# A change to a kernel

A Trainium2 kernel in raw Bass. Each change is traced through the code before it is run; then its result is given, and at the end why.

## The inputs

From the reference program:

~~~python
D_MODEL = 1024
BATCH = 1
SEQ = 512
DEPTH = 4
N_MIXERS = 4
EPS = 1e-6
CONV_WIDTH = 1024
CONV_K = 3
FOX_HEADS = 8
FOX_HEAD_DIM = 128
FOX_WIDTH = FOX_HEADS * FOX_HEAD_DIM
Q_BLOCK = 128
GDN_HEADS = 8
GDN_HEAD_DIM = 128
GDN_WIDTH = GDN_HEADS * GDN_HEAD_DIM
GDN_CONV_K = 4
GDN_CHUNK = 64
SWA_HEADS = 16
SWA_KV_HEADS = 4
SWA_GROUP = SWA_HEADS // SWA_KV_HEADS
SWA_HEAD_DIM = 64
SWA_WIDTH = SWA_HEADS * SWA_HEAD_DIM
SWA_KV_WIDTH = SWA_KV_HEADS * SWA_HEAD_DIM
WINDOW = 128
ROPE_THETA = 10000.0
N_CONV_LAYERS = (DEPTH + 3) // 4
N_FOX_LAYERS = (DEPTH + 2) // 4
N_GDN_LAYERS = (DEPTH + 1) // 4
N_SWA_LAYERS = DEPTH // 4
DEPTH_2 = 1
N_MEM = 256
SB_HEADS = 8
SB_HEAD_DIM = 64
SB_WIDTH = SB_HEADS * SB_HEAD_DIM
ML_HEADS = 4
ML_HEAD_DIM = 128
ML_WIDTH = ML_HEADS * ML_HEAD_DIM
ML_CONV = 4
ML_CHUNK = 128
XA_HEADS = 4
XA_HEAD_DIM = 128
XA_WIDTH = XA_HEADS * XA_HEAD_DIM
N_BRANCH = 3
D_FF = 2816
FF_CONV = 3
IN_TOTAL = sum(IN_SIZES)
_drawn_inputs = setup_inputs
def setup_inputs(seed=0):
    out = dict(first_inputs(seed))
    for name, value in second_inputs(seed + 1).items():
        if name != "x":
            out[name + "_2"] = value
    return out
def setup_inputs(seed=0):
    import zlib
    import numpy as np
    out = dict(_drawn_inputs(seed))
    spreads = {}
    factors = {'swa_sinks': 8.0,
     'g_mix_2': 4.313,
     'ml_conv_b_2': 64.0,
     'ml_b_i_2': 200.0,
     'ml_g_out_2': 34.358,
     'g_mem_2': 8.0,
     'xa_g_q_2': 8.0,
     'xa_g_k_2': 8.0,
     'g_ffn_2': 13.55,
     'ff_conv_b_2': 27.482}
    for name, (base, spread) in spreads.items():
        noise = np.random.default_rng([zlib.crc32(name.encode()), seed]).standard_normal(out[name].shape)
        drawn = base * np.exp(spread * noise) if base else spread * noise
        out[name] = __import__('jax').numpy.asarray(drawn.astype(out[name].dtype))
    for name, factor in factors.items():
        out[name] = (out[name] * factor).astype(out[name].dtype)
    return out
~~~

## The kernel

This version passes the check below. Parts that the changes do not touch are left out, as marked.

~~~python
from contextlib import ExitStack
import numpy as np
import concourse.bass as bass
from concourse import mybir
P = 128
T = 512
D = 1024
NT = T // P
ND = D // P
MEM = 256
FOX_H = GDN_H = 8
ML_H = XA_H = 4
SWA_H, SWA_KV = 16, 4
SB_H = 8
HD = 64
# ... lines 16 to 18 left out
NEG = -1e30
KU = 8
RAW, SPLIT, BANKS = 3, 3, 3
def stream():
    units, tiles = [], {}
    def tile(weight, i, kc, cols, operand, tokens=T, k0=0, tag=None):
        tiles[tag or (weight, i)] = len(tiles)
        for k in range(0, kc, KU):
            n = min(KU, kc - k)
            units.append((weight, i, k0 + k, n, cols, operand, tokens, k == 0, k + n == kc, len(tiles) - 1))
# ... lines 29 to 32 left out
        for part in (1, 2, 0, 3):
# ... lines 34 to 37 left out
        for part in range(4):
# ... lines 39 to 43 left out
        for part in range(4):
# ... lines 45 to 57 left out
        for part in range(4):
            tile("w_ml", part * ML_H + h, ND, P, "xw4")
    for j in range(SB_H // 2):
        for part in range(3):
# ... lines 62 to 81 left out
UNITS, TILES = stream()
LAST_UNIT = {u[9]: n for n, u in enumerate(UNITS)}
WEIGHTS = {u[0]: None for u in UNITS}
# ... lines 85 to 89 left out
for _n, _k in COL_NAMES:
    COL[_n] = sum(k for _, k in COL_NAMES[:len(COL)])
NCOL = sum(k for _, k in COL_NAMES)
ROW_NAMES = ["fox_b_f", "gdn_a_log", "gdn_dt_bias", "ml_b_i_2", "ml_b_f_2"]
SM = {"fox": 0, "swa": 32, "xa": 48}
SCORES = {"fox": 0, "swa": 32, "xa": 64}
SCALED = {"fox": 0, "swa": 32, "xa": 40}
# ... lines 97 to 103 stand in the diff
    m = {"ident": p == f, "ones": p >= 0 * f, "mean_d": (p >= 0 * f) / D, "mean_h": (p >= 0 * f) / P,
         "upper_incl": f >= p, "upper": f > p, "neg_lower_incl": -1.0 * (f <= p), "neg_ones": -1.0 * (p >= 0 * f),
         "causal_add": np.where(f <= p, 0, NEG), "window_add": np.where(f > p, 0, NEG)}
    half = HD // 2
    rot = np.zeros((P, P))
    for o in range(P):
        lo = o % HD < half
        rot[o + half if lo else o - half, o] = -1.0 if lo else 1.0
    m["rot"] = rot
# ... lines 113 to 126 stand in the diff
    freq = (np.float32(10000.0) ** (-np.arange(half, dtype=np.float32) / np.float32(half))).astype(np.float32)
    return np.ascontiguousarray(freq[np.arange(P) % half][:, None])
def block_program(nc, a, out):
    f32, f32r, i32 = mybir.dt.float32, mybir.dt.float32r, mybir.dt.int32
    ALU, ACT, AX = mybir.AluOpType, mybir.ActivationFunctionType, mybir.AxisListType
    mult, add, sub, mx, mn = ALU.mult, ALU.add, ALU.subtract, ALU.max, ALU.min
    with ExitStack() as ctx:
        def sb(name, shape, dt=f32):
            return ctx.enter_context(nc.sbuf_tensor(name, shape, dt))
        sems = {}
        def s(name):
            if name not in sems:
                sems[name] = ctx.enter_context(nc.semaphore(name))
            return sems[name]
        x = sb("x", [P, ND, T])
        xw_hi, xw_lo = sb("xw_hi", [P, ND, T], f32r), sb("xw_lo", [P, ND, T], f32r)
        y_hi, y_lo = sb("y_hi", [P, 8, T], f32r), sb("y_lo", [P, 8, T], f32r)
        with nc.sbuf_tensor("spare", [P, 8, T], f32) as spare:
# ... lines 145 to 147 left out
        w_hi, w_lo = sb("w_hi", [P, SPLIT, KU * P], f32r), sb("w_lo", [P, SPLIT, KU * P], f32r)
        rstd = sb("rstd", [P, T])
        cols, mats = sb("cols", [P, NCOL]), sb("mats", [P, len(MATS), P])
        rows = sb("rows", [8, len(ROW_NAMES)])
# ... lines 152 to 155 left out
        ps_lin = ctx.enter_context(nc.psum_tensor("ps_lin", [P, BANKS, T], f32))
        ps_att = ctx.enter_context(nc.psum_tensor("ps_att", [P, 4, T], f32))
        ps_aux = ctx.enter_context(nc.psum_tensor("ps_aux", [P, T], f32))
        operands = {"y": (y_hi, y_lo), "merged": (xw_hi, xw_lo), "u": (y_hi, y_lo)}
        def carve():
            at = [0]
# ... lines 162 to 174 left out
        def mat(name):
            return mats[:, MAT[name], :]
# ... lines 177 to 181 left out
        def blk(ap, i, n=1):
            return ap[:, i * P:(i + n) * P]
# ... lines 184 to 187 left out
        TWO_PI = [2 * np.pi, 6.28125, float(np.float32(0.0019350051879882812)), 2 * np.pi - 6.28125 - 0.0019350051879882812]
        PI_F = float(np.nextafter(np.float32(np.pi), np.float32(0)))
# ... lines 190 to 192 left out
        A = carve()
        conv = dict(c=A(T), u=A(2 + T), t=A(T), b=A(T), z=A(T), s=A(T))
        A = carve()
        fox = dict(q=A(2, T), k=A(2, T), v=A(2, T), z=A(2, T), L=A(NT, T), PT=A(NT, T), cb=A(T), vt=A(NT, P),
                   c=A(T), ab=A(T), r1=A(T), ones=A(T), st=A(3, NT))
        A = carve()
        gdn = dict(q=A(2, T), k=A(2, T), v=A(2, T), z=A(2, T), kb=A(T), qd=A(2, T), DT=A(T), LT=A(T), Tm=A(T), U=A(T),
                   QK=A(T), eG=A(2, T), kd=A(T), beta=A(T), g=A(T), u=A(3 + T), t=A(T), n=A(T),
                   S=A(P), cols=A(4, NT, 8), ea=A(1))
        gdn.update(be=gdn["kb"], el=gdn["qd"][:, 0, :], r1=gdn["DT"], r2=gdn["LT"], r3=gdn["kd"], ones=gdn["QK"],
                   nwT=gdn["LT"], vn=gdn["Tm"], X=[None] + [spare[:, i, :] for i in range(6)], kbg=spare[:, 6, :], vb=spare[:, 7, :])
        mem_sq = arena[:, 0:ND * MEM]
        A = carve()
        swa = dict(k=A(4, T), v=A(2, T), cos=A(T), sin=A(T), q=A(T), qr=A(T), z=A(3, T), L=[A(NT, 2 * P) for _ in range(3)],
                   PT=A(2, 2 * NT - 1, P), st=A(8, NT), s2=v_tmp[:])
        swa["L"].append(sq[:, 1:3, :].rearrange("p a (b c) -> p (a b) c", b=2))
        A = carve()
        mk = A(2 * ND, MEM)
        memx = spare[:, 4:8, :].rearrange("p a (c t) -> p (a c) t", t=MEM)
        kv_end = 2 * ND * MEM
        mem_k, mem_v = mk[:, 0:XA_H, :], mk[:, XA_H:2 * XA_H, :]
        A = carve()
# ... lines 215 to 217 left out
        ml.update(g=ml["t2"], ones=ml["rn"], r1=ml["den"])
        A = carve()
# ... lines 220 to 224 left out
        A = carve()
# ... lines 226 to 228 left out
        A = carve()
        ff = dict(v=A(2 + T), g=A(2 + T), tv=A(T), tg=A(2, T), s=A(2, T))
        A = carve()
        A(2 * XA_H * MEM)
        xf = A(ND, T)
        def tile_of(weight, i):
            return TILES[(weight, i)]
        def bank_read(t):
            return s(f"evacuated{t % BANKS}")
# ... lines 238 to 243 stand in the diff
        block = ctx.enter_context(nc.Block())
        @block.sync
        def _(sp):
            def weights(n):
                w, i, k0, kc, c = UNITS[n][:5]
                sp.dma_start(raw[:, n % RAW, 0:kc * c], a[w][i][:, k0 * c:(k0 + kc) * c]).then_inc(s(f"w_raw{n % RAW}"), 16)
            for m in range(ND):
# ... lines 251 to 253 left out
                if m in (0, 1, 3):
                    weights((m + 1) // 2)
            sp.dma_start(mats[:].rearrange("p a b -> p (a b)"), a["mats"]).then_inc(s("mats_in"), 16)
            sp.dma_start(rows[:], a["rows"]).then_inc(s("small_in"), 16)
            sp.dma_start(freq[:], a["freq"]).then_inc(s("small_in"), 16)
            sp.dma_start(sinks[:], a["sinks"]).then_inc(s("small_in"), 16)
            for n in range(RAW, len(UNITS)):
                sp.wait_ge(s("w_split"), n - RAW + 1)
                weights(n)
            for m in range(ND):
                sp.wait_ge(bank_read(TILES[("down", 2, m)]), reads(TILES[("down", 2, m)]))
# ... lines 265 to 267 left out
        def _(pool):
            pool.memset(v_tmp[:, 0:P], 1.0 / D).then_inc(s("mean_set"), 1)
            for n, (w, i, k0, kc, c, _, _, _, _, t) in enumerate(UNITS):
                pool.wait_ge(s(f"w_raw{n % RAW}"), 16 * (n // RAW + 1))
                if n >= SPLIT:
                    pool.wait_ge(s("unit_done"), n - SPLIT + 1)
                pool.tensor_scalar(w_hi[:, n % SPLIT, 0:kc * c], raw[:, n % RAW, 0:kc * c], 1.0, 0.0, mult, add).then_inc(s("w_rounded"), 1)
        @block.vector
        def _(dve):
# ... lines 277 to 280 left out
            def step(ins):
                ins.then_inc(s("dve_step"), 1)
                dve.wait_ge(s("dve_step"), made("dve_step"))
            def tt(o, p, q, op):
                return dve.tensor_tensor(o, p, q, op)
            def ts(o, p, a1, op0, a2=None, op1=None):
                return dve.tensor_scalar(o, p, a1, a2, op0, op1) if op1 else dve.tensor_scalar(o, p, a1, None, op0)
# ... lines 288 to 290 left out
            def subtract(n):
                kc, c = UNITS[n][3], UNITS[n][4]
                dve.wait_ge(s("w_rounded"), n + 1)
                tt(w_lo[:, n % SPLIT, 0:kc * c], raw[:, n % RAW, 0:kc * c], w_hi[:, n % SPLIT, 0:kc * c].bitcast(f32), sub).then_inc(s("w_split"), 1)
                lo_done[0] = n + 1
            def weights(t):
                while lo_done[0] < min(LAST_UNIT[t] + SPLIT, len(UNITS)):
                    subtract(lo_done[0])
            def take(t, ahead=True):
# ... lines 300 to 302 left out
                dve.wait_ge(s("unit_done"), LAST_UNIT[t] + 1)
                return ps_lin[:, t % BANKS, :], f"evacuated{t % BANKS}"
            def evac(t, dst, n=P, tokens=T, scale=None, ahead=True):
                ps, freed = take(t, ahead)
                tt(dst, ps[0:n, 0:tokens], (rstd if scale is None else scale)[0:n, 0:tokens], mult).then_inc(s(freed), 1)
                dve.wait_ge(s(freed), reads(t))
# ... lines 309 to 312 left out
            def normed(m, norm):
                name, base = NORM_COL[norm]
                ts(xw_hi[:, m, :], x[:, m, :], col(name, base + m), mult).then_inc(s("x_ready"), 1)
# ... lines 316 to 318 left out
            def add_square(k, m):
                if k and m:
                    dve.wait_ge(s("sq_ready"), ND * k + m + 1)
                    tt(sq[:, 0, :], sq[:, 0, :], sq[:, 1 + m % 2, :], add).then_inc(s("sq_added"), 1)
                    dve.wait_ge(s("sq_added"), made("sq_added"))
            def residual(tiles, norm, beside=None):
                for m in range(ND):
                    ps, freed = take(tiles[m])
                    tt(x[:, m, :], x[:, m, :], ps, add).then_inc(s(freed), 1)
                    dve.wait_ge(s(freed), reads(tiles[m]))
# ... lines 329 to 380 left out
            for r in range(FOX_H + 1):
# ... lines 382 to 384 left out
                if h >= 0:
                    st = F["st"]
                    dve.wait_ge(s("fox_cb"), h + 1)
                    for i in range(NT):
# ... lines 389 to 394 left out
                        ts(st[:, 0, i:i + 1], st[:, 0, i:i + 1], -1.0, mult).then_inc(s("sm_max"), 1)
# ... lines 396 to 398 left out
                if h >= 0:
                    for i in range(NT):
# ... lines 401 to 403 left out
                        ts(F["L"][:, i, 0:n], F["L"][:, i, 0:n], st[:, 2, i:i + 1], mult).then_inc(s("sm_p"), 1)
# ... lines 405 to 430 left out
            ts(F["r2"][R8, :], F["r2"][R8, :], row("gdn_dt_bias", 8), add).then_inc(s("softplus_in"), 1)
# ... lines 432 to 435 left out
            for c in range(NT):
                dve.tensor_tensor_scan(blk(F["g"][R8, :], c), blk(F["ones"][R8, :], c), blk(F["r2"][R8, :], c), 0.0, mult, add).then_inc(s("gdn_cumsum"), 1)
# ... lines 438 to 440 left out
            ts(F["r2"][R8, :], F["g"][R8, :], -1.0, mult).then_inc(s("rows_ready"), 1)
# ... lines 442 to 445 left out
            def gdn_tile(r, part):
# ... lines 447 to 461 left out
                for k in range(3):
                    yield
                    tap = stt(F["t"], F["u"][:, k:k + T], col("gdn_w_conv", k * 24 + j), F["t"], mult, add)
# ... lines 465 to 469 left out
                weights(t)
                yield
                if part:
                    dve.wait_ge(s("gdn_rn"), 2 * r + part)
                    dst = F["qkv"[part - 1]][:, r % 2, :]
# ... lines 475 to 482 stand in the diff
                dve.wait_ge(s("gdn_bcG"), h + 1)
                for c in range(NT):
                    stt(blk(F["DT"], c), blk(ps_att[:, 2, :], c), F["cols"][:, 3, c, h:h + 1], mat("before"), add, mn).then_inc(s("gdn_diff"), 1)
                dve.wait_ge(s("gdn_diff"), NT * (h + 1))
            def gdn_head(h, fill):
# ... lines 488 to 492 left out
                fill(GDN_FILL["tok"])
                dve.wait_ge(s("gdn_tok"), 2 * h + 1)
                step(tt(chunks(F["kbg"]), chunks(ps_att[:, 1, :]), column(1, h), mult))
                tt(chunks(F["kd"]), chunks(ps_att[:, 1, :]), column(2, h), mult).then_inc(s("gdn_kd"), 1)
                dve.wait_ge(s("gdn_tok"), 2 * h + 2)
                tt(chunks(F["vb"]), chunks(ps_att[:, 2, :]), column(0, h), mult).then_inc(s("gdn_vb"), 1)
                dve.wait_ge(s("gdn_vb"), h + 1)
                fill(GDN_FILL["squares"])
                fill(GDN_FILL["A"])
                if h:
                    gdn_out_scale(h - 1)
# ... lines 504 to 529 stand in the diff
                            if h:
                                gdn_out_gate(h - 1)
                        fill(1)
                fill(1)
                for c in range(NT):
                    dve.wait_ge(s("gdn_vn"), NT * h + c + 1)
                    dve.tensor_copy(blk(F["vn"], c), blk(ps_att[:, 1, :], c)).then_inc(s("gdn_vn_out"), 1)
                    dve.wait_ge(s("gdn_vn_out"), made("gdn_vn_out"))
                    if c < NT - 1:
                        dve.wait_ge(s("gdn_S"), (NT - 1) * h + c + 1)
                        if c == 0:
                            dve.tensor_copy(F["S"], ps_aux[:, 0:P]).then_inc(s("gdn_state"), 1)
                        else:
                            stt(F["S"], F["S"], F["eG"][:, h % 2, (c + 1) * P - 1:(c + 1) * P], ps_aux[:, 0:P], mult, add).then_inc(s("gdn_state"), 1)
# ... lines 544 to 555 left out
            for r in range(GDN_H + 1):
                done = 0
# ... lines 558 to 577 left out
            def mem_normed(m):
                if m == 0:
                    dve.wait_ge(s("mem_sq"), 4)
                    for n in (4, 2, 1):
                        tt(mem_sq[:, 0:n * MEM], mem_sq[:, 0:n * MEM], mem_sq[:, n * MEM:2 * n * MEM], add).then_inc(s("mem_added"), 1)
# ... lines 583 to 585 left out
            def swa_angles():
# ... lines 587 to 598 left out
                ts(rr, ang, PI_F, mn, -PI_F, mx).then_inc(s("swa_angle"), 1)
# ... lines 600 to 605 left out
            residual([tile_of("gdn_w_out", m) for m in range(ND)], 3, beside)
# ... lines 607 to 613 left out
            for kt in range(2):
                evac(tile_of("swa_w_in", 8 + kt), F["q"], )
                for g in range(2):
# ... lines 617 to 619 left out
                    tt(F["k"][:, 2 * kt + g, :], F["k"][:, 2 * kt + g, :], F["qr"], add).then_inc(s("swa_k"), 1)
# ... lines 621 to 628 left out
            def swa_query(j):
                ps, _ = take(tile_of("swa_w_in", j))
# ... lines 631 to 909 left out
        def _(act):
# ... lines 911 to 917 left out
            def activation(o, i, func, **k):
                if func in table and table[func] != loaded[0]:
                    loaded[0] = table[func]
                    act.preload_act_table_set(loaded[0])
                return act.activation(o, i, func, **k)
# ... lines 923 to 926 left out
            def step(ins):
                ins.then_inc(s("act_step"), 1)
                act.wait_ge(s("act_step"), made("act_step"))
# ... lines 930 to 947 left out
            def norm(tiles=None):
                k = norm_no[0]
                for m in range(ND):
                    if tiles:
                        act.wait_ge(bank_read(tiles[m]), reads(tiles[m]))
# ... lines 953 to 961 left out
            for j in range(ND):
                act.wait_ge(bank_read(tile_of("conv_w_in", 3 * ND + j)), reads(tile_of("conv_w_in", 3 * ND + j)))
                if j:
                    act.wait_ge(s("y_ready"), j)
# ... lines 966 to 974 left out
            for r in range(FOX_H + 1):
                h = r - 1
                st = F["st"]
                if h >= 0:
                    act.wait_ge(s("fox_bc"), h + 1)
                    activation(F["cb"], ps_aux[:], ACT.Copy).then_inc(s("fox_cb"), 1)
# ... lines 981 to 987 left out
                    activation(F["vt"].rearrange("p a b -> p (a b)"), ps_aux[:], ACT.Copy).then_inc(s("v_out"), 1)
                    act.wait_ge(s("v_out"), made("v_out"))
                    for j in range(1, NT, 2):
                        act.wait_ge(s("sm_turned"), NT * h + j + 1)
                        activation(F["PT"][:, j, j * P:], ps_att[:, j, j * P:], ACT.Copy).then_inc(s("fox_pt_act"), 1)
                        act.wait_ge(s("fox_pt_act"), made("fox_pt_act"))
                if r < FOX_H:
# ... lines 995 to 1002 stand in the diff
            act.wait_ge(bank_read(tile_of("gdn_w_beta", 0)), reads(tile_of("gdn_w_beta", 0)))
            activation(F["r1"][R8, :], F["r1"][R8, :], ACT.Tanh, scale=0.5).then_inc(s("gdn_tanh"), 1)
            act.wait_ge(s("gdn_tanh"), made("gdn_tanh"))
# ... lines 1006 to 1015 left out
            for c in range(NT):
                activation(blk(F["el"][R8, :], c), blk(F["g"][R8, :], c), ACT.Exp, scale=-1.0, bias=F["g"][R8, (c + 1) * P - 1:(c + 1) * P]).then_inc(s("gdn_eg"), 1)
# ... lines 1018 to 1039 left out
            def gdn_decay(h):
# ... lines 1041 to 1044 left out
                activation(F["DT"], F["DT"], ACT.Exp).then_inc(s("gdn_decay"), 1)
            def gdn_head(h, fill):
                gdn_decay(h)
                fill(GDN_FILL["tok"])
                if h:
                    gdn_rms(h - 1)
                fill(GDN_FILL["squares"])
                use(ACT.Silu)
                t = tile_of("gdn_w_in", 24 + h)
                act.wait_ge(bank_read(t), reads(t))
                activation(F["z"][:, h % 2, :], F["z"][:, h % 2, :], ACT.Silu).then_inc(s("z_silu"), 1)
# ... lines 1056 to 1069 stand in the diff
                activation(F["nwT"], ps_att[:, 2, :], ACT.Copy, scale=-1.0).then_inc(s("gdn_nw"), 1)
                fill(1)
                for c in range(NT - 1):
                    fill(1)
                act.wait_ge(s("gdn_out"), h + 1)
                if h:
                    act.wait_ge(s("y_ready"), 2 * ND + h)
                activation(v_tmp[:], ps_att[:, 0, :], ACT.Copy).then_inc(s("gdn_o"), 1)
# ... lines 1078 to 1085 left out
            for r in range(GDN_H + 1):
                done = 0
# ... lines 1088 to 1109 left out
            norm([tile_of("gdn_w_out", m) for m in range(ND)])
# ... lines 1111 to 1113 left out
            activation(F["cos"], F["cos"], ACT.Sin, scale=-1.0, bias=float(np.pi / 2)).then_inc(s("swa_sin"), 1)
            act.wait_ge(s("swa_sin"), made("swa_sin"))
            activation(F["sin"], F["sin"], ACT.Sin).then_inc(s("swa_sin"), 1)
            for vt in range(2):
                act.wait_ge(s("v_turned"), VT["swa"] + vt + 1)
                activation(F["v"][:, vt, :], ps_aux[:], ACT.Copy).then_inc(s("swa_v"), 1)
            def swa_raw(j):
                t = tile_of("swa_w_in", j)
                act.wait_ge(s("swa_qcos"), j + 1)
                activation(F["qr"], ps_lin[:, t % BANKS, :], ACT.Copy).then_inc(bank_read(t), 1)
            def swa_silu(j):
                use(ACT.Silu)
                act.wait_ge(bank_read(tile_of("swa_w_in", 12 + j)), reads(tile_of("swa_w_in", 12 + j)))
                activation(F["z"][:, j % 3, :], F["z"][:, j % 3, :], ACT.Silu).then_inc(s("z_silu"), 1)
            def swa_turned(j):
                if j:
                    act.wait_ge(s("sm_out"), 8 + j)
                for half in range(2):
                    for pairs in range(2):
                        act.wait_ge(s("sm_turned"), SCORES["swa"] + 2 * (2 * j + half) + pairs + 1)
                        b0, nb = (0, 3) if pairs == 0 else (3, 4)
                        activation(F["PT"][:, half, b0:b0 + nb, :].rearrange("p b c -> p (b c)"), ps_att[:, 2 * half + pairs, 0:nb * P], ACT.Copy).then_inc(s("swa_pt"), 1)
# ... lines 1136 to 1174 left out
            for r in range(ML_H + 1):
                h = r - 1
                for part in range(4):
# ... lines 1178 to 1204 left out
                    if r < ML_H:
# ... lines 1206 to 1210 left out
                        elif part == 3:
                            act.wait_ge(bank_read(t), reads(t))
# ... lines 1213 to 1215 left out
            def sb_logs(n):
                L, t = F["L"][n % 2], F["W"][n % 4]
                for b in range(NT):
                    act.wait_ge(s("sb_z"), NT * n + b + 1)
                    activation(L[:, OFF[b]:OFF[b] + T - b * P], ps_att[:, b, b * P:], ACT.Copy, scale=HD ** -0.5).then_inc(s("sb_L"), 1)
# ... lines 1221 to 1235 left out
            def xa_square(h):
                act.wait_ge(bank_read(tile_of("w_xa", h)), reads(tile_of("w_xa", h)))
# ... lines 1238 to 1243 left out
            def gate(n):
                act.wait_ge(bank_read(tile_of("w_gate", n)), reads(tile_of("w_gate", n)))
# ... lines 1246 to 1269 left out
        def _(pe):
            waited = {}
            def need(name, n):
                if n > waited.get(name, 0):
                    pe.wait_ge(s(name), n)
                    waited[name] = n
            at = [0, 0]
            y_layer = {"conv_w_out": 0, "fox_w_out": 1, "gdn_w_out": 2, "swa_w_out": 3}
            def project(chunks):
                for _ in range(chunks):
                    n, k = at
                    weight, i, k0, kc, c, operand, tokens, first, last, t = UNITS[n]
# ... lines 1282 to 1289 left out
                    elif operand == "mem":
                        need("mem_ready", kk + 1)
                        hi, lo = (z[:, (kk % 2) * MEM:(kk % 2 + 1) * MEM] for z in y_at(8 + kk // 2))
                    else:
                        base = {"w_ml_out_2": 4, "w_xa_out_2": 8}.get(operand, 0)
                        ready = {"w_sb_out_2": ("sb_y", kk + 1), "w_ml_out_2": ("ml_y", kk + 1), "w_xa_out_2": ("xa_y", kk + 1),
                                 "merged": ("merged", kk + 1), "u": ("u_ready", kk + 1)}.get(operand)
                        need(*(ready or ("y_ready", ND * y_layer[weight] + kk + 1)))
                        hi, lo = y_at((base + kk) % 12)
                    wh, wl = w_hi[:, slot, k * c:(k + 1) * c], w_lo[:, slot, k * c:(k + 1) * c]
                    o = ps_lin[0:c, bank, 0:tokens]
                    pe.matmul(o, wh, hi, start=first and k == 0, stop=False)
                    pe.matmul(o, wh, lo, start=False, stop=False)
                    ins = pe.matmul(o, wl, hi, start=False, stop=last and k == kc - 1)
# ... lines 1304 to 1327 stand in the diff
                    while at[0] < len(UNITS) and UNITS[at[0]][9] == t:
                        project(1)
            aux_reader = [("rstd_ready", 1)]
# ... lines 1331 to 1333 left out
            def mm(o, l, r, start=True, stop=True):
                return pe.matmul(o, l, r, start=start, stop=stop)
            def tr(o, i, n=P):
                return pe.transpose(o, i, mat("ident")[0:n, 0:n])
            def spread(o, rws, n, h):
                return mm(o, mat("ident")[0:n, h:h + 1].to_broadcast([n, P]), rws[0:n, :])
            def sum_squares(k):
                pe.wait_ge(*aux("rstd_ready", k + 1))
                pe.wait_ge(s("sq_added"), (ND - 1) * k)
                mm(ps_aux[:], mat("mean_d"), sq[:, 0, :]).then_inc(s("ss_done"), 1)
# ... lines 1344 to 1348 left out
            def first_tile(t, k):
                need("w_split", t + 1)
                need("xw_ready", k + 1)
                wh, wl = w_hi[:, t, k * P:(k + 1) * P], w_lo[:, t, k * P:(k + 1) * P]
# ... lines 1353 to 1355 left out
                if k == ND - 1:
                    last.then_inc(s("unit_done"), 1)
# ... lines 1358 to 1372 left out
            for r in range(FOX_H + 1):
# ... lines 1374 to 1377 left out
                if h >= 0:
# ... lines 1379 to 1381 left out
                    pe.wait_ge(bank_read(tile_of("fox_w_in", h)), reads(tile_of("fox_w_in", h)))
                    pe.wait_ge(bank_read(tile_of("fox_w_in", 8 + h)), reads(tile_of("fox_w_in", 8 + h)))
                    pe.wait_ge(s("fox_pt_dve"), 2 * h)
                    pe.wait_ge(s("fox_pt_act"), 2 * h)
                    for i in range(NT):
                        mm(ps_att[:, i, 0:(i + 1) * P], blk(F["q"][:, b, :], i), F["k"][:, b, 0:(i + 1) * P]).then_inc(s("sm_scores"), 1)
                if r < FOX_H:
                    tile()
                if h >= 0:
                    pe.wait_ge(bank_read(tile_of("fox_w_in", 16 + h)), reads(tile_of("fox_w_in", 16 + h)))
# ... lines 1392 to 1419 left out
            EARLY = 2 * ND - 1
# ... lines 1421 to 1428 left out
            def gdn_tile(r, part):
                if part in (1, 2):
                    pe.wait_ge(s("gdn_sq"), 2 * r + part)
                    pe.wait_ge(*aux("gdn_rn", 2 * r + part))
                    mm(ps_aux[:], mat("ones"), sq[:, 1, :]).then_inc(s("gdn_ss"), 1)
            def four(o, l, r, start=True, stop=True):
                for c in range(NT):
                    last = mm(blk(o, c), l(c), r(c), start, stop)
                return last
# ... lines 1438 to 1442 left out
            def gdn_head(h, fill):
                q_, k_, v_ = (F[n][:, h % 2, :] for n in "qkv")
                X, Y, Z, V = (ps_att[:, i, :] for i in range(4))
                B = lambda name: (lambda c: blk(F[name], c))
# ... lines 1447 to 1455 left out
                for c in range(NT):
                    last = tr(blk(Z, c), blk(v_, c))
# ... lines 1458 to 1460 left out
                fill(GDN_FILL["squares"])
                fill(GDN_FILL["A"])
                pe.wait_ge(s("gdn_kb"), h + 1)
                pe.wait_ge(s("gdn_osq"), h)
                four(X, lambda c: blk(k_, c), B("kb")).then_inc(s("gdn_A"), 1)
                pe.wait_ge(s("gdn_kd"), h + 1)
                four(Y, lambda c: blk(k_, c), lambda c: blk(q_, c)).then_inc(s("gdn_A"), 1)
                fill(GDN_FILL["U0"])
# ... lines 1469 to 1487 stand in the diff
                        pe.wait_ge(s("gdn_QK"), h + 1)
                    else:
# ... lines 1490 to 1506 stand in the diff
                        pe.wait_ge(s("gdn_nw"), h + 1)
                        pe.wait_ge(s("gdn_state"), (NT - 1) * h + c)
                        mm(blk(Y, c), blk(F["nwT"], c), F["S"], False, True).then_inc(s("gdn_vn"), 1)
                        mm(blk(X, c), F["S"], blk(F["qd"][:, h % 2, :], c), True, False)
                        if c == 1 and h < GDN_H - 1:
                            spread_decay(h + 1)
                        if c == 2 and h < GDN_H - 1:
                            spread_beta(h + 1)
                    pe.wait_ge(s("gdn_vn_out"), NT * h + c + 1)
                    if c < NT - 1:
                        pe.wait_ge(*aux("gdn_state", (NT - 1) * h + c + 1))
                        mm(ps_aux[:, 0:P], blk(F["kd"], c), blk(F["vn"], c)).then_inc(s("gdn_S"), 1)
                    last = mm(blk(X, c), blk(F["vn"], c), blk(F["QK"], c), not c, True)
# ... lines 1520 to 1526 stand in the diff
                pe.wait_ge(s("gdn_osq"), h + 1)
                mm(ps_aux[:], mat("mean_h"), sq[:, 0, :]).then_inc(s("gdn_oss"), 1)
            for r in range(GDN_H + 1):
                done = [0 if r else EARLY]
                def fill(n, r=r, done=done):
                    for _ in range(n):
                        if r < GDN_H and done[0] < 4 * ND:
# ... lines 1534 to 1539 stand in the diff
                fill(max(0, 4 * ND - done[0]))
                if not r:
# ... lines 1542 to 1548 stand in the diff
            tile(4)
            sum_squares(3)
            F = swa
            for kt in range(2):
                t = tile_of("swa_w_in", 8 + kt)
                pe.wait_ge(bank_read(t), reads(t))
                pe.wait_ge(s("gdn_o"), GDN_H)
                pe.wait_ge(s("gdn_nw"), GDN_H)
                pe.wait_ge(s("swa_k"), 2 * kt)
                for g in range(2):
                    mm(ps_att[:, 2 * g, :], mat(f"dup{g}"), F["q"])
                    mm(ps_att[:, 2 * g + 1, :], mat(f"duprot{g}"), F["q"]).then_inc(s("swa_kdup"), 1)
                tile()
            for vt in range(2):
                pe.wait_ge(bank_read(tile_of("swa_w_in", 10 + vt)), reads(tile_of("swa_w_in", 10 + vt)))
# ... lines 1564 to 1569 left out
            def swa_rotate(j):
                pe.wait_ge(bank_read(tile_of("swa_w_in", j)), reads(tile_of("swa_w_in", j)))
                pe.wait_ge(*aux("swa_q", j + 1))
                mm(ps_aux[:], mat("rot"), F["qr"]).then_inc(s("swa_qrot"), 1)
# ... lines 1574 to 1639 left out
            EARLY = 3
# ... lines 1641 to 1785 left out
def kernel(**inputs):
# ... lines 1787 to 1789 left out
    fox, gdn, win = i["fox_w_in"][0], i["gdn_w_in"][0], i["w_in_2"][0]
    at = np.cumsum([0, 512, 512, 512, 512, 512, 512, 512, 4, 4, 512, 3072])
# ... lines 1792 to 1815 left out
~~~

## The check

Each version is built for the chip and then run in the instruction-level simulator with its race detector on. The run must end, and the outputs must be finite and agree with the reference within bounds. A version can fail by a data race, a semaphore race, a deadlock, NaN or inf, wrong values, a read of memory that it has not written, or a refusal by the build. The simulator fills memory that was never written with NaN and refuses most reads of bytes that still belong to an earlier tile.

## Change 1, to the kernel above

~~~diff
--- before.py
+++ after.py
@@ -97,7 +97,7 @@
 VT = {"fox": 0, "swa": 8, "xa": 10, "ml": 12, "sb": 16}
 MATS = ["ident", "ones", "mean_d", "mean_h", "upper_incl", "upper", "neg_lower_incl", "neg_ones",
         "window_add", "causal_add", "rot"] + [f"dup{g}" for g in range(2)] + [f"duprot{g}" for g in range(2)] \
-    + ["before", "pairs0", "pairs12", "pairs34", "pairs56"]
+    + ["before", "pairs0_ident", "pairs1234", "pairs5"]
 MAT = {n: i for i, n in enumerate(MATS)}
 def constants():
     p, f = np.arange(P)[:, None], np.arange(P)[None, :]
@@ -113,14 +113,14 @@
     for g in range(2):
         dup = 1.0 * (p == g * HD + f % HD)
         m[f"dup{g}"], m[f"duprot{g}"] = dup, dup @ rot
-    m["before"] = np.where(p < f, 0, NEG)
-    m["pairs0"] = 1.0 * (p == f) - 1.0 * ((f % 2 == 1) & (p == f - 1))
+    m["before"] = np.where(p <= f, 0, NEG)
+    q, f = p % HD, np.arange(HD)[None, :]
+    m["pairs0_ident"] = np.concatenate([-1.0 * ((f % 2 == 1) & (q == f - 1)), 1.0 * (q == f)], axis=1)
     def pairs(l):
-        s, j = 1 << l, np.arange(P // 2)[None, :]
-        c = j // s * 2 * s + j % s
-        return 1.0 * (p == c) - 1.0 * ((p // (2 * s) == j // s) & (p % (2 * s) >= s))
-    for l in (1, 3, 5):
-        m[f"pairs{l}{l + 1}"] = np.concatenate([pairs(l), pairs(l + 1)], axis=1)
+        s, j = 1 << l, np.arange(HD // 2)[None, :]
+        return -1.0 * ((q // (2 * s) == j // s) & (q % (2 * s) >= s))
+    m["pairs1234"] = np.concatenate([pairs(l) for l in range(1, 5)], axis=1)
+    m["pairs5"] = np.concatenate([pairs(5), np.zeros((P, P - HD // 2))], axis=1)
     return np.ascontiguousarray(np.stack([m[n].astype(np.float32) for n in MATS], axis=1).reshape(P, -1))
 def inv_freq():
     half = HD // 2
@@ -238,6 +238,7 @@
         def reads(t):
             return t // BANKS + 1
         GDN_FILL = {"tok": 4, "squares": 4, "A": 5, "U0": 3}
+        LAST_FILL = sum(GDN_FILL.values())
         BRANCHES = ("w_sb_out_2", "w_ml_out_2", "w_xa_out_2")
         NORM_COL = [("norm_w", 0), ("norm_w", ND), ("norm_w", 2 * ND), ("norm_w", 3 * ND), ("g_mix_2", 0), ("g_ffn_2", 0)]
         X_IN = [("x_in0", 16), ("x_in1", 16), ("x_in2", 32), ("x_in2", 32), ("x_in3", 32), ("x_in3", 32), ("x_in4", 32), ("x_in4", 32)]
@@ -475,8 +476,8 @@
                     stt(dst, dst, GDN_SCALE if part == 1 else 1.0, F["n"], mult, mult).then_inc(s("gdn_qk"), 1)
             def chunks(ap):
                 return ap.rearrange("p (c t) -> p c t", c=NT)
-            def over_chunks(m):
-                return m.unsqueeze(1).to_broadcast([P, NT, m.shape[1]])
+            def over_chunks(m, n=P):
+                return m.unsqueeze(1).to_broadcast([n, NT, m.shape[1]])
             def column(i, h):
                 return F["cols"][:, i, :, h:h + 1].to_broadcast([P, NT, P])
             def gdn_decay(h):
@@ -504,26 +505,29 @@
                 dve.wait_ge(s("gdn_A"), 2 * h + 1)
                 dve.wait_ge(s("gdn_decay"), h + 1)
                 step(tt(F["LT"], ps_att[:, 0, :], F["DT"], mult))
-                step(tt(chunks(F["LT"]), chunks(F["LT"]), over_chunks(mat("ident")), add))
-                tt(chunks(F["U"]), chunks(F["LT"]), over_chunks(mat("pairs0")), mult).then_inc(s("gdn_U0"), 1)
-                step(tt(chunks(F["DT"]), chunks(F["DT"]), over_chunks(mat("ident")), add))
+                U0 = chunks(F["U"])[:, :, 0:HD]
+                for top in (0, HD):
+                    step(tt(U0[top:top + HD], chunks(F["LT"])[top:top + HD, :, top:top + HD], over_chunks(mat("pairs0_ident")[top:top + HD, 0:HD], HD), mult))
+                tt(U0, U0, over_chunks(mat("pairs0_ident")[:, HD:]), add).then_inc(s("gdn_U0"), 1)
                 dve.wait_ge(s("gdn_A"), 2 * h + 2)
                 tt(F["QK"], ps_att[:, 1, :], F["DT"], mult).then_inc(s("gdn_QK"), 1)
                 fill(GDN_FILL["U0"])
                 fill(1)
                 for l in range(1, 7):
                     d = 1 << l
-                    part = lambda ap, i: ap.rearrange("p (b two d) -> p b two d", two=2, d=d)[:, :, i, :]
-                    X = part(F["X"][l], 0).rearrange("p (c b) d -> p c b d", c=NT)
-                    sign = mat(f"pairs{(l - 1) // 2 * 2 + 1}{(l - 1) // 2 * 2 + 2}")[:, (l - 1) % 2 * HD:(l - 1) % 2 * HD + HD]
+                    part = lambda ap: ap[:, 0:NT * HD].rearrange("p (b two d) -> p b two d", two=2, d=d)[:, :, 0, :]
                     dve.wait_ge(s("gdn_XT"), 6 * h + l)
-                    tt(X, ps_att[:, 2, 0:2 * P].rearrange("p (c b d) -> p c b d", c=NT, d=d),
-                       over_chunks(sign).rearrange("p c (b d) -> p c b d", d=d), mult).then_inc(s("gdn_X"), 1)
+                    if l < 6:
+                        sign = mat("pairs1234")[:, (l - 1) * HD // 2:l * HD // 2] if l < 5 else mat("pairs5")[:, 0:HD // 2]
+                        tt(part(F["X"][l]).rearrange("p (c b) d -> p c b d", c=NT), ps_att[:, 2, 0:P].rearrange("p (c b d) -> p c b d", c=NT, d=d),
+                           over_chunks(sign).rearrange("p c (b d) -> p c b d", d=d), mult).then_inc(s("gdn_X"), 1)
+                    else:
+                        ts(F["X"][l][HD:, 0:NT * HD], ps_att[HD:, 2, 0:NT * HD], -1.0, mult).then_inc(s("gdn_X"), 1)
                     dve.wait_ge(s("gdn_X"), 6 * h + l)
                     fill(1)
                     if l < 6:
                         dve.wait_ge(s("gdn_TX"), 5 * h + l)
-                        dve.tensor_copy(part(F["Tm"], 0), ps_att[:, 1, 0:2 * P].rearrange("p (b d) -> p b d", d=d)).then_inc(s("gdn_T"), 1)
+                        tt(part(F["Tm"]), part(F["Tm"]), ps_att[:, 1, 0:P].rearrange("p (b d) -> p b d", d=d), add).then_inc(s("gdn_T"), 1)
                         dve.wait_ge(s("gdn_T"), 5 * h + l)
                         if l == 3:
                             step(tt(F["qd"][:, h % 2, :], q_, F["eG"][:, h % 2, :], mult))
@@ -995,8 +999,8 @@
                     act.wait_ge(bank_read(tile_of("fox_w_in", 24 + r)), reads(tile_of("fox_w_in", 24 + r)))
                     activation(F["z"][:, r % 2, :], F["z"][:, r % 2, :], ACT.Silu).then_inc(s("z_silu"), 1)
                     act.wait_ge(s("z_silu"), made("z_silu"))
-            for l in range(1, 7):
-                step(act.activation(gdn["X"][l].rearrange("p (c t) -> p c t", c=NT), mat("ident").unsqueeze(1).to_broadcast([P, NT, P]), ACT.Copy))
+            for l in range(1, 6):
+                step(act.activation(gdn["X"][l][:, 0:NT * HD].rearrange("p (c t) -> p c t", c=NT), mat("pairs0_ident")[:, HD:].unsqueeze(1).to_broadcast([P, NT, HD]), ACT.Copy))
             norm([tile_of("fox_w_out", m) for m in range(ND)])
             F = gdn
             R8 = slice(0, 8)
@@ -1056,14 +1060,18 @@
                 fill(GDN_FILL["A"])
                 fill(GDN_FILL["U0"])
                 act.wait_ge(s("gdn_U0T"), h + 1)
-                activation(F["Tm"], ps_att[:, 2, :], ACT.Copy).then_inc(s("gdn_T0"), 1)
+                activation(F["Tm"][:, 0:NT * HD], ps_att[:, 2, 0:NT * HD], ACT.Copy).then_inc(s("gdn_T0"), 1)
                 fill(1)
                 for l in range(1, 7):
                     d = 1 << l
                     fill(1)
                     act.wait_ge(s("gdn_XU"), 6 * h + l)
-                    activation(F["U"].rearrange("p (b two d) -> p b two d", two=2, d=d)[:, :, 1, :],
-                               ps_att[:, 3, 0:2 * P].rearrange("p (b d) -> p b d", d=d), ACT.Copy).then_inc(s("gdn_U"), 1)
+                    U = F["U"].rearrange("p (c t) -> p c t", c=NT)
+                    if l < 6:
+                        activation(U[:, :, 0:HD].rearrange("p c (b two d) -> p c b two d", two=2, d=d)[:, :, :, 1, :],
+                                   ps_att[:, 3, 0:P].rearrange("p (c b d) -> p c b d", c=NT, d=d), ACT.Copy).then_inc(s("gdn_U"), 1)
+                    else:
+                        activation(U[0:HD, :, HD:], ps_att[0:HD, 3, 0:NT * HD].rearrange("p (c t) -> p c t", c=NT), ACT.Copy).then_inc(s("gdn_U"), 1)
                     if l < 6:
                         fill(1)
                 act.wait_ge(s("gdn_w"), h + 1)
@@ -1304,24 +1312,26 @@
                     if k == kc - 1:
                         ins.then_inc(s("unit_done"), 1)
                     at[:] = (n, k + 1) if k < kc - 1 else (n + 1, 0)
+            def three_one(k, j):
+                n = at[0] + j
+                weight, i, _, kc, c, operand, tokens, first, last, t = UNITS[n]
+                if k == 0:
+                    need("w_split", n + 1)
+                    need(f"evacuated{t % BANKS}", reads(t - BANKS))
+                need("y_ready", ND * y_layer[weight] + k + 1)
+                wh, wl = w_hi[:, n % SPLIT, k * c:(k + 1) * c], w_lo[:, n % SPLIT, k * c:(k + 1) * c]
+                o = ps_lin[0:c, t % BANKS, 0:tokens]
+                pe.matmul(o, wh, y_hi[:, k, :], start=k == 0, stop=False)
+                pe.matmul(o, wh, y_lo[:, k, :], start=False, stop=False)
+                ins = pe.matmul(o, wl, y_hi[:, k, :], start=False, stop=k == kc - 1)
+                if k == kc - 1:
+                    ins.then_inc(s("unit_done"), 1)
             def three(k0, k1):
-                n0 = at[0]
                 for k in range(k0, k1):
-                    for n in range(n0, n0 + BANKS):
-                        weight, i, _, kc, c, operand, tokens, first, last, t = UNITS[n]
-                        if k == 0:
-                            need("w_split", n + 1)
-                            need(f"evacuated{t % BANKS}", reads(t - BANKS))
-                        need("y_ready", ND * y_layer[weight] + k + 1)
-                        wh, wl = w_hi[:, n % SPLIT, k * c:(k + 1) * c], w_lo[:, n % SPLIT, k * c:(k + 1) * c]
-                        o = ps_lin[0:c, t % BANKS, 0:tokens]
-                        pe.matmul(o, wh, y_hi[:, k, :], start=k == 0, stop=False)
-                        pe.matmul(o, wh, y_lo[:, k, :], start=False, stop=False)
-                        ins = pe.matmul(o, wl, y_hi[:, k, :], start=False, stop=k == kc - 1)
-                        if k == kc - 1:
-                            ins.then_inc(s("unit_done"), 1)
+                    for j in range(BANKS):
+                        three_one(k, j)
                 if k1 == ND:
-                    at[:] = (n0 + BANKS, 0)
+                    at[:] = (at[0] + BANKS, 0)
             def tile(n=1):
                 for _ in range(n):
                     t = UNITS[at[0]][9]
@@ -1469,19 +1479,27 @@
                 pe.wait_ge(s("gdn_vb"), h + 1)
                 pe.wait_ge(s("gdn_U0"), h + 1)
                 for c in range(NT):
-                    last = tr(blk(Z, c), blk(F["U"], c))
+                    for top in (0, HD):
+                        rows = slice(top, top + HD)
+                        last = mm(Z[rows, c * HD:(c + 1) * HD], F["U"][rows, c * P:c * P + HD], mat("ident")[rows, rows])
                 last.then_inc(s("gdn_U0T"), 1)
                 fill(1)
                 for l in range(1, 7):
                     d = 1 << l
-                    half = lambda ap, c, i: blk(ap, c).rearrange("p (b two d) -> p b two d", two=2, d=d)[:, :, i, :]
-                    to = lambda ap, c: ap[:, c * HD:(c + 1) * HD].rearrange("p (b d) -> p b d", d=d)
+                    n = HD
+                    tiles = [(c, slice(b, b + n), b, b % HD) for c in range(NT) for b in range(0, P, n)]
+                    half = lambda ap, at, i: ap[:, at:at + HD].rearrange("p (b two d) -> p b two d", two=2, d=d)[:, :, i, :]
+                    to = lambda ap, c: ap[:, c * HD // 2:(c + 1) * HD // 2].rearrange("p (b d) -> p b d", d=d)
                     if l == 1:
                         pe.wait_ge(s("gdn_T0"), h + 1)
                     else:
                         pe.wait_ge(s("gdn_T"), 5 * h + l - 1)
-                    for c in range(NT):
-                        last = mm(to(Z, c), blk(F["LT"], c), half(F["Tm"], c, 0))
+                    if l < 6:
+                        for c, rows, b, off in tiles:
+                            last = mm(to(Z[rows], c), F["LT"][rows, c * P + b:c * P + b + n], half(F["Tm"][rows], c * HD, 0))
+                    else:
+                        for c in range(NT):
+                            last = mm(Z[HD:, c * HD:(c + 1) * HD], F["LT"][0:HD, c * P + HD:(c + 1) * P], F["Tm"][0:HD, c * HD:(c + 1) * HD])
                     last.then_inc(s("gdn_XT"), 1)
                     fill(1)
                     if l == 1:
@@ -1490,17 +1508,28 @@
                         pe.wait_ge(s("gdn_U"), 6 * h + l - 1)
                     pe.wait_ge(s("gdn_X"), 6 * h + l)
                     if l < 6:
+                        for c, rows, b, off in tiles:
+                            last = mm(to(Y[rows], c), F["U"][rows, c * P + off:c * P + off + n], half(F["X"][l][rows], c * HD, 0))
+                        last.then_inc(s("gdn_TX"), 1)
+                        for c, rows, b, off in tiles:
+                            last = mm(to(V[rows], c), F["X"][l][rows, c * HD + off:c * HD + off + n], half(F["U"][rows], c * P, 1))
+                    else:
                         for c in range(NT):
-                            last = mm(to(Y, c), blk(F["U"], c), half(F["X"][l], c, 0))
-                        last.then_inc(s("gdn_TX"), 1)
-                    for c in range(NT):
-                        last = mm(to(V, c), blk(F["X"][l], c), half(F["U"], c, 1))
+                            last = mm(V[0:HD, c * HD:(c + 1) * HD], F["X"][l][HD:, c * HD:(c + 1) * HD], F["U"][HD:, c * P:c * P + HD])
                     last.then_inc(s("gdn_XU"), 1)
                     if l < 6:
                         fill(1)
                 pe.wait_ge(s("gdn_U"), 6 * h + 6)
-                mm(blk(Y, 0), blk(F["U"], 0), blk(F["vb"], 0)).then_inc(s("gdn_vn"), 1)
-                four(Z, B("kbg"), B("U")).then_inc(s("gdn_w"), 1)
+                def solved(c, stop):
+                    mm(blk(Y, c)[0:HD, :], F["U"][0:HD, c * P:c * P + HD], blk(F["vb"], c)[0:HD, :], True, stop)
+                    mm(blk(Y, c)[HD:, :], F["U"][0:HD, c * P + HD:(c + 1) * P], blk(F["vb"], c)[0:HD, :], True, False)
+                    return mm(blk(Y, c)[HD:, :], F["U"][HD:, c * P:c * P + HD], blk(F["vb"], c)[HD:, :], False, stop)
+                solved(0, True).then_inc(s("gdn_vn"), 1)
+                for c in range(NT):
+                    mm(Z[:, c * P:c * P + HD], blk(F["kbg"], c)[0:HD, :], F["U"][0:HD, c * P:c * P + HD])
+                    mm(Z[:, c * P + HD:(c + 1) * P], blk(F["kbg"], c)[0:HD, :], F["U"][0:HD, c * P + HD:(c + 1) * P], True, False)
+                    last = mm(Z[:, c * P + HD:(c + 1) * P], blk(F["kbg"], c)[HD:, :], F["U"][HD:, c * P:c * P + HD], False, True)
+                last.then_inc(s("gdn_w"), 1)
                 fill(1)
                 for c in range(NT):
                     if c:
@@ -1520,7 +1549,7 @@
                     if c == NT - 1:
                         last.then_inc(s("gdn_out"), 1)
                     else:
-                        mm(blk(Y, c + 1), blk(F["U"], c + 1), blk(F["vb"], c + 1), True, False)
+                        solved(c + 1, False)
                         fill(1)
             def gdn_squares(h):
                 pe.wait_ge(*aux("gdn_rno", h + 1))
@@ -1534,6 +1563,8 @@
                             project(1)
                             if done[0] % ND == ND - 1:
                                 gdn_tile(r, done[0] // ND)
+                        if r == GDN_H and LAST_FILL <= done[0] < LAST_FILL + 12:
+                            three_one((done[0] - LAST_FILL) // BANKS, (done[0] - LAST_FILL) % BANKS)
                         done[0] += 1
                 if r:
                     gdn_head(r - 1, fill)
@@ -1542,7 +1573,8 @@
                     spread_decay(0)
                     spread_beta(0)
             gdn_squares(GDN_H - 1)
-            tile(ND - 2)
+            three(4, ND)
+            tile(ND - 2 - BANKS)
             pe.wait_ge(*aux("rstd_mem", 1))
             pe.wait_ge(s("mem_added"), 3)
             mm(ps_aux[:, 0:MEM], mat("mean_d"), mem_sq[:, 0:MEM]).then_inc(s("mem_ss"), 1)
~~~

### Trace

1. The diff, hunk by hunk.
 - MATS: `pairs0`, `pairs12`, `pairs34`, `pairs56` become `pairs0_ident`, `pairs1234`, `pairs5`.
 - constants: `before` keeps its diagonal; the sign masks shrink to 64-row blocks.
 - `LAST_FILL` = 4+4+5+3 = 16.
 - `over_chunks` takes a partition count.
 - DVE head: LT and DT lose the identity add; U0, X[1..6] and Tm change layout.
 - ACT: prefill covers X[1..5], 256 columns; Tm copy is 256 wide; U copies have two forms.
 - PE: `three` is split into `three_one`; U0T, XT, TX and XU use 64x64 blocks; `solved` and the w product are built from blocks.
 - PE fill at r == 8 runs twelve `three_one`; the tail becomes `three(4, ND)` and `tile(ND - 2 - BANKS)`.

2. Constants. `pairs0_ident` is 64+64 columns, `pairs1234` is 4*32 = 128, `pairs5` is 32+96 = 128. Every matrix stacks at [128,128]. `q, f = p % HD, ...` rebinds f only after `before`, `dup` and `rot` exist. The mats buffer follows `len(MATS)`, so the DMA and the tile shrink together.

3. Is the new diagonal harmful? DT = exp(min(G_f - G_p, 0)) gives 1 at p = f, which the removed identity add supplied to QK. LT now carries a nonzero diagonal. U0 multiplies LT by a mask that is nonzero only at (f-1, f), then adds the identity, so the diagonal is dropped. At level l the mask keeps only rows q in the lower half of a 2s block, while Tm's column lives in the upper half; those terms never use LT[q,q]. Level 6 uses LT[0:64, 64:128], off the diagonal. Closed.

4. Levels 1 to 5, algebra. X's even halves now hold only -L21*T11, and the odd halves hold the prefilled identity. TX = U^T X gives -T22*L21*T11, and `tt(part(F["Tm"]), part(F["Tm"]), ..., add)` adds it while T11 stays. XU = X^T U[:, odd] returns U12 on even rows and U22 on odd rows. These are the same factors as a block inversion.

5. Shapes. For l = 1, d = 2: `part(X)` is [128, 64, 2], split by c=4 into [128,4,16,2]; PSUM 0:128 gives [128,4,16,2]; the sign is 32 columns, giving [128,4,16,2]. For l = 5, d = 32 all are [128,4,1,32]. `to(Z[rows], c)` is 32 columns at c*32, and `half(Tm[rows], c*64, 0)` is 32 columns. Each DVE `tt` has at most one PSUM input. The U0 halves start output and both inputs at partition 0 or 64 together, so the Trainium skill's quadrant hazard for two SBUF inputs of a Vector instruction does not arise.

6. Level 6. PE writes Z[64:128, c*64...] from LT and Tm partitions 0-63; DVE negates 256 columns into X[6][64:]; PE reads X[6][64:] and U[64:] into V[0:64]; ACT writes U[0:64, :, 64:]. X[6] is no longer prefilled, but only its upper partitions' 256 columns are read, all just written. U[64:, 64:128] is never read. `solved` reads U[0:64, 0:64], U[0:64, 64:128] and U[64:, 0:64]: all written. No unwritten read.

7. Orders. Does DVE's new read of Tm at l = 1 follow ACT's copy? ACT increments `gdn_T0`; PE waits for it before XT; DVE waits `gdn_XT` and then `gdn_TX`. Ordered. Tm's PE readers precede `gdn_TX` in PE's in-order matmuls. U's ACT write waits `gdn_XU`, after both PE reads of U. At l = 6 PE waits `gdn_T` 5h+5 and `gdn_U` 6h+5, both produced by l = 5. U0's three DVE writes are chained by `step`, so no same-engine read is stale.

8. Written bits. In `solved(c, False)` the first matmul starts in quadrants 0-1, the second starts in quadrants 2-3, and the third adds in 2-3. The Trainium skill's PSUM page puts the cleared zero region at bank times written quadrants, so the second start does not touch quadrants 0-1. The later `mm(blk(Y, c), blk(F["nwT"], c), F["S"], False, True)` finds both halves' bits set and adds. For Z's right half, start then add follow with no start between them.

9. Does `solved` collide? Its second matmul uses row tile 0 and its third row tile 64, both into Y[64:128]; the w product does the same into Z. The Trainium skill's PSUM page says different row tiles writing one bank and quadrant at once collide, and software must keep them apart. These two are adjacent on PE with no wait. On silicon this is a true hazard. In the check, both come from one in-order engine to the same accumulator; whether the simulator models row-tile concurrency is not settled by the printed lines. It stays a risk of kind B.

10. Name shadowing: `rows` in PE's `gdn_head` becomes local. The printed uses all follow an assignment; lines 1447 to 1455 are left out.

11. The fill count at r = 8. Sixteen calls come first (4+4+5+3), then 1 after U0T, 6 after XT, 5 after XU: done runs 16..27, so (k,j) runs (0,0)..(3,2). Four more calls bring done to 32, and `fill(max(0, 32 - 32))` adds none. Then `three(4, ND)` does k = 4..7 and moves `at` by 3; `tile(3)` makes six tiles as before. y_ready at k = 3 needs 16+4 = 20, heads 0-3, finished long before head 7's levels.

12. Can the early `three_one` block? Let U be the last gdn_w_in unit, assuming the output units come next. j = 2 at done = 18 needs `w_split` U+4. `weights(t)` stops at `LAST_UNIT[t] + SPLIT`, so the last tile alone gives U+3. If no other line subtracts unit U+3 before DVE waits `gdn_XT` of level 2, PE and DVE would wait on each other. The DVE loop's lines 558 to 577 and `take`'s lines 300 to 302 are left out; a `weights` call for the first output tile there would supply it. Raw and rounded slots do not forbid it: unit U+3 needs only `unit_done` U+1. The deciding line is unseen.

13. Banks: `three_one` at k = 0 waits for `evacuated` of tiles t-3, all gdn_w_in tiles evacuated by r = 7. No other use of `ps_lin` falls between done 16 and `three(4, ND)`. `unit_done` rises in j order at k = 7, matching the DVE residual's waits.

14. Weighing. The algebra, shapes, bits and semaphores close on printed lines. Two risks remain: the third weight unit's split (D, resting on omitted lines) and adjacent row tiles into one bank (B, dependent on the simulator). The riskiest new access is DVE's read-modify-write of Tm, closed by `gdn_T0` through `gdn_XT` to `gdn_TX`. The forecast is a pass, with a deadlock as the main alternative.

Verdict before the run: it passes the check (chance of passing: 62 in 100).

### Result

The version failed with a data race.

~~~text
PsumBankConflict: PSUM bank conflict (core 0): PE WRITE(ps_att) and the earlier PE WRITE(ps_att) both use PSUM bank 4, partitions 64-95, and nothing orders them: the earlier instruction is PE instruction #2542 and engine PE is only synchronized with PE instructions through #2540. PSUM collision: two Tensor Engine matmuls from different row tiles (stationary operands at SBUF partitions 0 and 64, tiling mode 64x64) write the same PSUM bank quadrant (partitions 64-127 and 64-127) without ordering. The PE array runs different row tiles of one tiling mode concurrently; on trn2 this is NRT error 1004 (PSUM_COLLISION) at 4 or more fp32 columns per matmul and silently wrong sums at 1-2 columns.
Prior Instruction I-11803 :  PE Matmult out=[dt.float32@ps_att_set+131584:[[2048, 64], [1, 128]]] in=[dt.float32@spare_set+3584:[[4096, 64], [1, 128]], dt.float32@arena_set+7232:[[12560, 64], [1, 64]]] start_tensor_calc=True stop_tensor_calc=False tile_size=(64, 64) tile_position=(0, 64) 
Current Instruction I-11804 :  PE Matmult out=[dt.float32@ps_att_set+131584:[[2048, 64], [1, 128]]] in=[dt.float32@spare_set+265728:[[4096, 64], [1, 128]], dt.float32@arena_set+811008:[[12560, 64], [1, 64]]] start_tensor_calc=False stop_tensor_calc=True tile_size=(64, 64) tile_position=(64, 64)  update:S[gdn_vn]++1
~~~

## Trying a fix

Step 9 found it. I-11803, at `tile_position=(0, 64)`, and I-11804, at `(64, 64)`, are the second and third matmuls of `solved`: `ps_att`, bank 4, partitions 64-127, contractions from SBUF partitions 0 and 64. The `gdn_w` product repeats the slip in `Z`.

~~~diff
--- before.py
+++ after.py
@@ -1072,4 +1072,5 @@
                                    ps_att[:, 3, 0:P].rearrange("p (c b d) -> p c b d", c=NT, d=d), ACT.Copy).then_inc(s("gdn_U"), 1)
                     else:
+                        step(activation(U[HD:, :, HD:], U[HD:, :, 0:HD], ACT.Copy))
                         activation(U[0:HD, :, HD:], ps_att[0:HD, 3, 0:NT * HD].rearrange("p (c t) -> p c t", c=NT), ACT.Copy).then_inc(s("gdn_U"), 1)
                     if l < 6:
@@ -1523,11 +1524,9 @@
                 def solved(c, stop):
                     mm(blk(Y, c)[0:HD, :], F["U"][0:HD, c * P:c * P + HD], blk(F["vb"], c)[0:HD, :], True, stop)
-                    mm(blk(Y, c)[HD:, :], F["U"][0:HD, c * P + HD:(c + 1) * P], blk(F["vb"], c)[0:HD, :], True, False)
-                    return mm(blk(Y, c)[HD:, :], F["U"][HD:, c * P:c * P + HD], blk(F["vb"], c)[HD:, :], False, stop)
+                    return mm(blk(Y, c)[HD:, :], F["U"][:, c * P + HD:(c + 1) * P], blk(F["vb"], c), True, stop)
                 solved(0, True).then_inc(s("gdn_vn"), 1)
                 for c in range(NT):
                     mm(Z[:, c * P:c * P + HD], blk(F["kbg"], c)[0:HD, :], F["U"][0:HD, c * P:c * P + HD])
-                    mm(Z[:, c * P + HD:(c + 1) * P], blk(F["kbg"], c)[0:HD, :], F["U"][0:HD, c * P + HD:(c + 1) * P], True, False)
-                    last = mm(Z[:, c * P + HD:(c + 1) * P], blk(F["kbg"], c)[HD:, :], F["U"][HD:, c * P:c * P + HD], False, True)
+                    last = mm(Z[:, c * P + HD:(c + 1) * P], blk(F["kbg"], c), F["U"][:, c * P + HD:(c + 1) * P])
                 last.then_inc(s("gdn_w"), 1)
                 fill(1)
~~~

The copy puts U22 under U12, so one 128-row contraction replaces each pair, and every row tile of `solved` and the w product starts at partition 0. The copy follows `gdn_XU` 6h+6, hence `gdn_U` 6h+5, and `step` completes it before `gdn_U` 6h+6. Mixed tile sizes in one bank are a small new risk. The larger one is the early `three_one`, whose third `w_split` rests on lines left out and could still deadlock. Chance of passing: 73 in 100.

The patched version deadlocked.

~~~text
DeadlockException: Deadlock detected!
simulate(): machine quiescent with 14 timeline(s) still parked — deadlock:
  Core 0: PE waits for DVE, DVE waits for PE.
  Core 0: PE is stuck at I-13985 (EventSemaphore, just before kernel.py:1325): w_split (Sem111) is 117 and must be >= 118. DVE I-4132 (TensorTensor, kernel.py:286) would add 1, but comes 43 instructions after I-4065, where DVE is stuck; 199 more instructions would add to it.
  Core 0: DVE is stuck at I-4065 (TensorTensor, kernel.py:286): gdn_XT (Sem161) is 43 and must be
~~~

### A second try, on top of the first

The first fault is gone: the run passes I-11804 and seven heads, and shows what it hid. PE parks on `w_split` 118 at 117. DVE parks on `gdn_XT`, 43; the line is cut, but level 2 of head 7 needs 6*7+2 = 44. In `fill`, done = 18 follows level 1's `gdn_XU` and calls `three_one(0, 2)`, which needs unit 117; PE never reaches level 2's XT. DVE's `weights` for the last gdn_w_in tile ends at 117 increments, and the next is 43 instructions past its wait, likely in the residual's `take`. The added `three_one` calls in `fill` set this off. DVE must subtract unit 117 before the levels; its slots need only unit 114 done. After `gdn_QK` it delays no needed signal and keeps the early matmuls.

~~~diff
--- before.py
+++ after.py
@@ -512,4 +512,6 @@
                 dve.wait_ge(s("gdn_A"), 2 * h + 2)
                 tt(F["QK"], ps_att[:, 1, :], F["DT"], mult).then_inc(s("gdn_QK"), 1)
+                if h == GDN_H - 1:
+                    weights(tile_of("gdn_w_out", 0))
                 fill(GDN_FILL["U0"])
                 fill(1)
~~~

`LAST_UNIT` of the first output tile is likely 115, so `weights` stops at 118, exactly what PE needs. Pool's rounding waits for `unit_done` 115, SP's load for `w_split` 115; both hold before head 7's levels, so no new cycle forms. The slot reuse is ordered through `w_rounded`. Later `weights` calls skip the finished unit. Remaining risks are the left-out order of the output tiles and the tail after head 7, not yet run. Chance of passing: 83 in 100.

The patched version passed the check.

The passing run confirms both repairs together: no bank conflict and no deadlock; the patched version was not run on a chip. Both faults are cured. The split survives in the levels and for the first 64 outputs, but the second 64 contract over 128 rows again, and each head gains an ACT copy. The early `three_one` calls stay. That `tile_of("gdn_w_out", 0)` ends at unit 115 was inferred, since the lines that order the output tiles are left out; the pass agrees with it.

## Why change 1 failed

The Trainium skill's PSUM page sets the rule: different row tiles may not write one bank and quadrant at the same time, and software must order them. Issue order on PE and the `start`/`stop` flags do not. Before the change each product was one 128-row contraction.

The second fault has its own rule: an engine may not park on a count that another engine raises only after a signal that the first sends later in its own program order. Before the change no output tile ran inside head 7's levels, so DVE could reach the subtraction.

A chip would meet both. For the first, the page measured error 1004 at four or more fp32 columns, and the matmuls of `solved` have 128 and those of the w product 64. The second is a cycle of semaphore waits, so PE and DVE would hang there too.

The trace in hindsight. Step 9 named the exact pair and called it "a true hazard", then left it at "whether the simulator models row-tile concurrency is not settled by the printed lines". The check runs with a race detector on and fails a version by a data race, so the PSUM page's rule was enough to forecast one. Step 8's "the third adds in 2-3" and its "start then add follow" for Z assume an order that the chip does not give; step 9's "one in-order engine" leans on the same order. Step 14's naming of the Tm update as the riskiest new access was therefore wrong.

Step 12's arithmetic is right: `weights` stops at U+3 splits while j = 2 needs U+4. The first try's run bore it out, with the `fill` and `three_one` lines unchanged, so the deadlock sat behind the bank conflict. Adding a `weights` call in head 7 before the levels, a place that the printed lines do offer, removed it in the patched version. Step 14 weighed both risks and still gave a pass the better odds.

To carry over. When matmuls write one PSUM bank and quadrant, as the partition halves of a split contraction do, check the start partitions of the stationary operands: different row tiles of one tiling mode need a wait or an explicit drain between them, even on the one TensorE queue and whether or not they accumulate. When work is moved earlier on one engine, recount every signal that it waits for at its new place.
